# A change to a kernel

A Trainium2 kernel in raw Bass. Each change is traced through the code before it is run; then its result is given, and at the end why.

## The inputs

From the reference program:

~~~python
D_MODEL = 1024
BATCH = 1
SEQ = 1024
DEPTH = 2
DEC_BATCH = 1
DEC_SEQ = 32
PAST_LEN = 512
CHUNK = 64
CONV_W = 4
A_HEADS = 8
A_DK = 128
A_DV = 128
A_QK = A_HEADS * A_DK
A_VW = A_HEADS * A_DV
A_CONV_CH = 2 * A_QK + A_VW
B_HEADS = 16
B_HD = 64
B_W = B_HEADS * B_HD
BAND_CHUNKS = 8
BAND_ROWS = BAND_CHUNKS * CHUNK
MAX_REL = 128
C_HEADS = 8
C_DK = 128
C_DV = 256
C_QK = C_HEADS * C_DK
C_VW = C_HEADS * C_DV
GATE_RANK = 16
GATE_TAU = 16.0
GLA_BLOCK = 16
MEM_LEN = 256
M_HEADS = 4
M_HD = 128
M_W = M_HEADS * M_HD
EPS = 1e-6
L0_SPLITS = (A_CONV_CH, A_HEADS, A_HEADS, A_VW, B_W, B_W, B_W, B_W)
L1_SPLITS = (C_QK, C_QK, C_VW, GATE_RANK, C_VW)
L0_IN = sum(L0_SPLITS)
L1_IN = sum(L1_SPLITS)
kernel_name = 'hybrid_streaming_encoder_step'
~~~

The reference program's inputs, by name, type and shape:

~~~text
x_prompt: float32 [1, 1024, 1024]
x_sample: float32 [1, 32, 1024]
mem_prompt: float32 [1, 256, 1024]
state_l0_gdn_conv: float32 [1, 3, 3072]
state_l0_gdn: float32 [1, 8, 128, 128]
cache_l0_band_k: float32 [1, 512, 16, 64]
cache_l0_band_v: float32 [1, 512, 16, 64]
cache_l0_mem_k: float32 [1, 256, 4, 128]
cache_l0_mem_v: float32 [1, 256, 4, 128]
state_l1_gla: float32 [1, 8, 128, 256]
cache_l1_mem_k: float32 [1, 256, 4, 128]
cache_l1_mem_v: float32 [1, 256, 4, 128]
l0_norm_g: float32 [1024]
l0_w_in: float32 [1024, 8208]
l0_conv_w: float32 [4, 3072]
l0_a_log: float32 [8]
l0_dt_bias: float32 [8]
l0_a_onorm_g: float32 [128]
l0_b_q_g: float32 [64]
l0_b_k_g: float32 [64]
l0_b_rel_bias: float32 [16, 257]
l0_w_out: float32 [2048, 1024]
l0_mnorm_g: float32 [1024]
l0_mem_norm_g: float32 [1024]
l0_w_mkv: float32 [1024, 1024]
l0_mk_g: float32 [128]
l0_w_mq: float32 [1024, 1024]
l0_mq_g: float32 [128]
l0_w_mo: float32 [512, 1024]
l1_norm_g: float32 [1024]
l1_w_in: float32 [1024, 6160]
l1_w_gate_up: float32 [16, 1024]
l1_gate_bias: float32 [1024]
l1_c_onorm_g: float32 [256]
l1_w_out: float32 [2048, 1024]
l1_mnorm_g: float32 [1024]
l1_mem_norm_g: float32 [1024]
l1_w_mkv: float32 [1024, 1024]
l1_mk_g: float32 [128]
l1_w_mq: float32 [1024, 1024]
l1_mq_g: float32 [128]
l1_w_mo: float32 [512, 1024]
~~~

## The kernel

This version passes the check below. Parts that the changes do not touch are left out, as marked.

~~~python
import math
from contextlib import ExitStack
import concourse.bass as bass
from concourse import mybir
F32 = mybir.dt.float32
ACT = mybir.ActivationFunctionType
ALU = mybir.AluOpType
AX = mybir.AxisListType
ds = bass.ds
D = 1024
KD = D // 128
NP, NS = 1024, 32
NTOK = NP + NS
TILES = 9
PAD = TILES * 128
CHUNK = 64
# ... lines 17 to 55 left out
MEM, M_H, M_D = 256, 4, 128
def turn_input(nc, ident, ones, eps, x_in, xT, gain, hT, ahead):
    with ExitStack() as ctx:
        def sb(n, shape):
            return ctx.enter_context(nc.sbuf_tensor("turn_" + n, shape, F32))
# ... lines 61 to 74 left out
        def cols(t):
            return slice(128 * t, 128 * t + rows(t))
        with nc.Block() as block:
# ... lines 78 to 108 left out
            def _(act):
                act.dma_start(g[:, :], gain.rearrange("(k p) -> p k", p=128), allow_slow_non_contiguous=True).then_inc(g_ld, 16)
                act.preload_act_table_set("natural_log_exp_and_others")
                def turned(t):
# ... lines 113 to 115 left out
                    act.activation(xT[:, :, cols(t)], TX[:, t % 2, :, 0:rows(t)], ACT.Copy).then_inc(x_act, 1)
# ... lines 117 to 130 left out
            def _(pool):
                pool.memset(ident[:, :], 0.0).then_inc(cleared, 1)
# ... lines 133 to 136 left out
            def _(dve):
# ... lines 138 to 146 left out
                for t in range(TILES):
# ... lines 148 to 153 left out
                    if t in BY_DVE:
                        dve.wait_ge(x_turned, t + 1)
                        dve.tensor_copy(xT[:, :, cols(t)], TX[:, t % 2, :, 0:r]).then_inc(x_dve, 1)
# ... lines 157 to 165 left out
def gdn(nc, ident, ones, eps, hT, W, w_ld, w_in, conv_w, conv_state, a_log, dt_bias, onorm_g, state_in,
        gate_rows, o_dram, conv_p, conv_s, state_p, state_s, mem, mem_layers, mem_T, xT, xT_dram, OF, S3, ahead):
    with ExitStack() as ctx:
        def sb(name, shape):
            return ctx.enter_context(nc.sbuf_tensor("gdn_" + name, shape, F32))
# ... lines 171 to 181 left out
        U = sb("U", [128, 3, 3 + NP + 3 + CHUNK])
        zraw = sb("zraw", [128, NTOK])
        conv = sb("conv", [128, 3, NP + 3 + CHUNK])
        act3 = sb("act3", [128, 3, PAD])
# ... lines 186 to 188 left out
        dec = xT[:, 0, :].rearrange("p (t n) -> p t n", n=128)
        AT = sb("AT", [128, TILES, 128])
        QK = sb("QK", [128, TILES, 128])
        TT = sb("TT", [128, TILES, 128])
        TI = AT[:, :, CHUNK:128]
        GO = dec[:, :, CHUNK:128]
        eyes = sb("eyes", [128, CHUNK])
# ... lines 196 to 205 left out
        tap = sb("tap", [128, NP + 3 + CHUNK])
# ... lines 207 to 220 left out
        X3 = ctx.enter_context(nc.psum_tensor("gdn_X3", [128, 3, 512], F32))
# ... lines 222 to 228 left out
        pt, px, pb = X3[:, 0, :], X3[:, 1, :], X3[:, 2, :]
        M = [buf[:, 0:KD, :].rearrange("p k n -> p (k n)") for buf in (AT, QK)]
# ... lines 231 to 252 left out
        kk_done, qk_done, at_ok, qk_ok = sem("kk_done"), sem("qk_done"), sem("at_ok"), sem("qk_ok")
# ... lines 254 to 282 left out
        def g3(buf, g):
            return buf[:, 3 * g:3 * g + 3, :]
        def own(buf, g):
            return buf[:, 3 * g:3 * g + 3, 0:CHUNK]
        def p3_own(bank, g):
            return bank[:, g, 0:3 * CHUNK].rearrange("p (t n) -> p t n", t=3)
        def p3(bank, g):
            return bank[:, g, 0:GC].rearrange("p (t n) -> p t n", t=3)
# ... lines 291 to 298 left out
        HALVES = (slice(0, CHUNK), slice(CHUNK, 2 * CHUNK))
        with nc.Block() as block:
            @block.sync
            def _(sp):
                def load_w(n, j, col):
                    sp.dma_start(W[:, j, :, :], w_cols[:, :, ds(col, 128)]).then_inc(w_ld[j], 16)
                def load_gates(n):
                    sp.dma_start(GB[:, 0:CW], gate_rows[ds(n, 1), 0:CW].to_broadcast([128, CW])).then_inc(gb_ld, 16)
                    for a, P in enumerate(HALVES):
                        chunks = gate_rows[ds(n, 1), :].rearrange("o (t a i) -> o t a i", a=2, i=CHUNK)[:, :, a, :]
                        sp.dma_start(GO[P, :, :], chunks.to_broadcast([CHUNK, TILES, CHUNK])).then_inc(gb_ld, 16)
# ... lines 310 to 413 left out
            def _(pe):
                def project(n):
                    m = 0
                    for p, j in enumerate(ORDER):
# ... lines 418 to 443 left out
                def turn_out(h, g):
# ... lines 445 to 449 left out
                    for t in range(3):
                        mm = pe.transpose(P3[:, 2, 128 * t:128 * t + 128], OI[:, 3 * g + t, :], ident[:, :])
                    mm.then_inc(o_turn, 1)
                def head(h, more, before):
# ... lines 454 to 466 left out
                    for g in range(3):
                        for t in range(3):
                            c = 384 * g + 128 * t
                            mm = pe.transpose(X3[:, g, 128 * t:128 * t + 128], act3[:, 1, c:c + 128], ident[:, :])
                        mm.then_inc(k_turn, 1)
                    wait(pe, o_add, h * TILES)
                    for g in range(3):
                        if g == 2:
                            wait(pe, o_fin, h * 3)
                        for t in range(3):
                            for a, P in enumerate(HALVES):
                                k = act3[:, 1, 384 * g + 128 * t + 64 * a:384 * g + 128 * t + 64 * a + 64]
                                mm = pe.matmul(P3[P, g, 64 * t:64 * t + 64], k, k, start=True, stop=True)
                        mm.then_inc(kk_done, 1)
                    fill(FILL["q"])
                    pe.wait_ge(silu, h * 6 + 4)
                    for g in range(3):
                        pe.wait_ge(k_rows, h * 3 + g + 1)
                        for t in range(3):
                            c = 384 * g + 128 * t
                            mm = pe.transpose(X3[:, g, 128 * t:128 * t + 128], act3[:, 0, c:c + 128], ident[:, :])
                        mm.then_inc(q_turn, 1)
                    fill(FILL["qk"])
# ... lines 490 to 498 stand in the diff
                    for g in range(3):
                        pe.wait_ge(qk_ok, h * 3 + g + 1)
                        for t in range(3):
                            c = 384 * g + 128 * t
                            mm = pe.transpose(X3[:, g, 128 * t:128 * t + 128], act3[:, 2, c:c + 128], ident[:, :])
                        mm.then_inc(v_turn, 1)
                    pe.wait_ge(tails_ok, h * 2 + 2)
                    pe.transpose(X3[0:18, 2, GC:GC + 128], tails[:, :], ident[:, :]).then_inc(v_turn, 1)
                    for l in range(1, LEVELS):
                        for g in range(3):
                            pe.wait_ge(masked, h * 18 + 3 * l + g + 1)
                            pe.wait_ge(tm_ok, h * 15 + 3 * (l - 1) + g + 1)
                            for t in range(3):
                                for P in HALVES:
                                    mm = pe.matmul(P3[P, g, 64 * t:64 * t + 64], BT[P, 3 * g + t, 0:64], TM[P, 3 * g + t, 0:64],
                                                   start=True, stop=True)
                            mm.then_inc(v_done, 1)
                        for g in range(3):
# ... lines 517 to 521 left out
                            for t in range(3):
                                for P in HALVES:
                                    mm = pe.matmul(X3[P, g, 64 * t:64 * t + 64], VV[P, 3 * g + t, 0:64], TI[P, 3 * g + t, :],
# ... lines 525 to 528 left out
                    for g in range(3):
# ... lines 530 to 534 left out
                        for t in range(3 * g, 3 * g + 3):
                            mm = pe.matmul(X3[:, g, 128 * (t - 3 * g):128 * (t - 3 * g) + 128], TT[:, t, :], VB[:, t, :],
# ... lines 537 to 542 left out
                    for c in range(N):
                        t, a, P, _ = chunk(c)
# ... lines 545 to 555 left out
                        pe.matmul(X3[:, c % 2, 0:128], WQ[:, t, 2 * a:2 * a + 2, :], state,
# ... lines 557 to 561 left out
                        pe.matmul(X3[:, 2, 0:128], KZ[:, a, t, :], Ub[:, t % 2, :], start=True, stop=True).then_inc(su_done, 1)
                        if ends_tile(c):
# ... lines 564 to 567 left out
                            pe.matmul(P3[:, t % 2, 0:128], QK[:, t, :], Ub[:, t % 2, :], start=True, stop=True).then_inc(o_done, 1)
# ... lines 569 to 577 left out
                def turn_mem(m):
                    pe.wait_ge(m_scaled, m + 1)
                    for r in range(2):
                        wait(pe, m_ok, 2 * (2 * m + r - 1))
                        for k in range(4):
                            c = 512 * r + 128 * k
                            mm = pe.transpose(X3[:, 2 - r, 128 * k:128 * k + 128], M[m][:, c:c + 128], ident[:, :])
# ... lines 585 to 587 left out
                for c, (c0, w) in enumerate(BANKS):
# ... lines 589 to 592 left out
                for n in range(24):
                    mm = pe.transpose(pt[:, 7 * n:7 * n + 7], raw7[:, 128 * n:128 * n + 128], ident[0:7, 0:7])
# ... lines 595 to 604 left out
                for q, (row, p0) in enumerate(((G, 0), (beta, 32), (eg, 0), (egl, 0))):
                    for t in range(TILES):
                        c = (q * TILES + t) * H_A
                        bank = pb if p0 else px
                        mm = pe.transpose(bank[:, c:c + H_A], row[:, 128 * t:128 * t + 128], ident[p0:p0 + H_A, p0:p0 + H_A])
# ... lines 610 to 619 left out
            def _(act):
                def proj_copy(n, m):
# ... lines 622 to 626 left out
                    else:
# ... lines 628 to 633 left out
                        if c0 + w > NP:
                            w = NP - c0
                            act.activation(dst[:, 0:w], pj[:, m % 2, 0:w], ACT.Copy)
                            dst = U[:, j, 6 + NP:6 + NTOK]
                            act.activation(dst, pj[:, m % 2, w:w + NS], ACT.Copy).then_inc(proj_out, 1)
                            return
                    act.activation(dst, pj[:, m % 2, 0:w], ACT.Copy).then_inc(proj_out, 1)
                def mem_copy(i):
# ... lines 642 to 648 left out
                    act.activation(mem_out[m], pj[:, m, :], ACT.Copy).then_inc(mk_out, 1)
                def gates(n, g):
                    act.wait_ge(diffs, n * TILES + 3 * g + 3)
                    act.activation(own(dec, g), own(dec, g), ACT.Exp).then_inc(dec_ok, 1)
                def head(h, more, before):
# ... lines 654 to 663 left out
                    def silu_of(j, sem, value):
                        act.wait_ge(sem, value)
                        act.activation(act3[:, j, 0:NP], conv[:, j, 0:NP], ACT.Silu).then_inc(silu, 1)
                        act.activation(act3[:, j, NP:CW], conv[:, j, NP + 3:], ACT.Silu).then_inc(silu, 1)
# ... lines 668 to 675 left out
                    for g in range(3):
                        act.wait_ge(k_turn, h * 3 + g + 1)
                        act.activation(g3(KR, g), p3(X3, g), ACT.Copy)
                        for t in range(3):
                            s = act.activation(VV[:, 3 * g + t, :], X3[:, g, 128 * t:128 * t + 128], ACT.Square,
# ... lines 681 to 689 left out
                    for g in range(3):
                        act.wait_ge(q_turn, h * 3 + g + 1)
                        for t in range(3):
                            s = act.activation(VV[:, 3 * g + t, :], X3[:, g, 128 * t:128 * t + 128], ACT.Square,
# ... lines 694 to 704 left out
                    for l in range(1, LEVELS):
                        for g in range(3):
# ... lines 707 to 709 left out
                            act.activation(own(VV, g), p3_own(P3, g), ACT.Copy).then_inc(v_out, 1)
                        jobs(steps_at("level", l))
                    for g in range(3):
                        act.wait_ge(w_done, h * 3 + g + 1)
                        act.activation(WQ[:, 3 * g:3 * g + 3, 0:4:3, :],
                                       P3[:, g, 0:GC].rearrange("p (t s n) -> p t s n", t=3, s=2), ACT.Copy).then_inc(w_out, 1)
                    jobs(steps_at("chain", 0))
                    act.wait_ge(q_sq, h * 3 + 3)
                    for c in range(N):
                        t, a, P, X = chunk(c)
                        act.wait_ge(ws_done, h * N + c + 1)
                        act.activation(OI[P, t, :], X3[X, c % 2, 0:128], ACT.Copy).then_inc(inter_ok, 1)
# ... lines 722 to 777 left out
                for m in range(2):
                    act.activation(M[m], M[m], ACT.Copy, scale=mss[:, 1, m:m + 1]).then_inc(m_scaled, 1)
# ... lines 780 to 796 left out
            def _(dve):
# ... lines 798 to 800 left out
                def difference(n, t):
# ... lines 802 to 804 left out
                    dve.scalar_tensor_tensor(dec[:, t, 0:64], GO[:, t, :], gn[:, t:t + 1], causal[:, 0:64],
# ... lines 806 to 814 left out
                def head(h, more, before):
# ... lines 816 to 820 left out
                    for a in range(2):
                        P = slice(64 * a, 64 * a + 64)
                        dve.tensor_copy(cz[P, a, :], tok[P, ds(h, 1), 3, :].rearrange("p o t -> p (o t)")).then_inc(params, 1)
# ... lines 824 to 828 left out
                    n = NP + 3 + CHUNK
                    wait(dve, silu, h * 6)
                    for x, j in enumerate((1, 0)):
# ... lines 832 to 854 left out
                    for g in range(3):
                        dve.wait_ge(kk_done, h * 3 + g + 1)
                        dve.wait_ge(dec_ok, h * 3 + g + 1)
                        for t in range(3 * g, 3 * g + 3):
                            s = dve.scalar_tensor_tensor(AT[:, t, 0:64], P3[:, g, 64 * (t - 3 * g):64 * (t - 3 * g) + 64],
                                                         cc[:, t:t + 1], dec[:, t, 0:64], ALU.mult, ALU.mult)
                        s.then_inc(at_ok, 1)
                    dve.tensor_scalar(negc[:, :], cc[:, :], -1.0, None, ALU.mult).then_inc(k_coef, 1)
                    eye = eyes[:, :].unsqueeze(1).broadcast_to([128, 3, 64])
                    wait(dve, u0_done, h * 3)
                    wait(dve, o_done, h * TILES)
# ... lines 866 to 872 stand in the diff
                        dve.tensor_tensor(g3(TI, g), eye, own(BT, g), ALU.subtract).then_inc(tt_ok, 1)
                    for g in range(3):
                        dve.wait_ge(tt_ok, h * 18 + g + 1)
                        dve.transpose(own(TM, g), g3(TI, g)).then_inc(tm_ok, 1)
                    dve.wait_ge(rk_ok, h * 2 + 2)
                    for g in range(3):
                        dve.wait_ge(v_turn, h * 4 + (g + 1 if g < 2 else 4))
                        dve.tensor_tensor(g3(VB, g), p3(X3, g), by_token(rk, g), ALU.mult).then_inc(vb_ok, 1)
                    wait(dve, st_tail, h * 96)
                    dve.tensor_copy(tailsT[:, :], X3[0:18, 2, GC:GC + 128]).then_inc(tail_out, 1)
                    for l in range(1, LEVELS):
                        for g in range(3):
                            dve.wait_ge(x_done, h * 15 + 3 * (l - 1) + g + 1)
                            if l < LAST:
                                dve.tensor_tensor(g3(TI, g), g3(TI, g), p3_own(X3, g), ALU.subtract).then_inc(tt_ok, 1)
                                dve.wait_ge(tt_ok, h * 18 + 3 * l + g + 1)
                                dve.transpose(own(TM, g), g3(TI, g)).then_inc(tm_ok, 1)
                            else:
                                for P in HALVES:
                                    mm = dve.tensor_tensor(g3(TT, g)[P, :, P], g3(TI, g)[P, :, :], p3_own(X3, g)[P, :, :], ALU.subtract)
# ... lines 893 to 898 left out
                    for g in range(3):
                        dve.wait_ge(u0_done, h * 3 + g + 1)
                        dve.tensor_tensor(g3(CU, g), p3(X3, g), by_token(cc, g), ALU.mult).then_inc(cu_ok, 1)
# ... lines 902 to 913 left out
                    for c in range(N):
                        t, a, P, _ = chunk(c)
# ... lines 916 to 922 left out
                        dve.scalar_tensor_tensor(Ub[P, t % 2, :], X3[P, c % 2, 0:128], negc[P, t:t + 1], CU[P, t, :],
# ... lines 924 to 931 left out
                        dve.scalar_tensor_tensor(dst, src, EG[:, 64 * c + 63:64 * c + 64], X3[:, 2, 0:128],
# ... lines 933 to 961 left out
                last = G[:, :].rearrange("p (c n) -> p c n", n=CHUNK)[:, :, CHUNK - 1:CHUNK].broadcast_to([H_A, PAD // CHUNK, CHUNK])
                step(dve.tensor_tensor(egl[:, :].rearrange("p (c n) -> p c n", n=CHUNK), last,
                                       G[:, :].rearrange("p (c n) -> p c n", n=CHUNK), ALU.subtract))
# ... lines 965 to 968 left out
                for m in range(2):
                    for r in range(2):
                        dve.wait_ge(m_turn, 2 * m + r + 1)
                        for l in range(2):
                            dve.tensor_tensor(mT[l][m][:, 4 * r:4 * r + 4, :], X3[:, 2 - r, :].rearrange("p (k n) -> p k n", k=4),
# ... lines 974 to 981 left out
                dve.memset(QK[:, :, :], 0.0)
# ... lines 983 to 993 left out
            def _(pool):
# ... lines 995 to 998 left out
                pool.memset(fresh[:, :].rearrange("p (c n) -> p c n", n=CHUNK)[:, :, 0:1], 0.0).then_inc(cleared, 1)
                pool.memset(GB[:, CW:PAD], 0.0)
                pool.memset(act3[:, :, CW:PAD], 0.0)
# ... lines 1002 to 1021 left out
                pool.tensor_copy(causal[CHUNK:128, 0:CHUNK], causal[CHUNK:128, CHUNK:128]).then_inc(p_step, 1)
                pool.wait_ge(p_step, 4 + 3 * LEVELS)
                pool.tensor_copy(level[CHUNK:128, :, 0:CHUNK], level[CHUNK:128, :, CHUNK:128]).then_inc(p_step, 1)
                for a, P in enumerate(HALVES):
                    pool.wait_ge(p_step, 5 + 3 * LEVELS + a)
                    pool.tensor_copy(eyes[P, :], ident[P, P]).then_inc(p_step, 1)
                pool.wait_ge(p_step, 7 + 3 * LEVELS)
                def scale_out(h, g):
                    pool.wait_ge(o_rs, h * 3 + g + 1)
                    pool.tensor_tensor(g3(OI, g), g3(OI, g), by_token(rs, g), ALU.mult).then_inc(o_scaled, 1)
# ... lines 1032 to 1037 left out
                def conv_values(n, steps):
                    w = NP + 3 + CHUNK
# ... lines 1040 to 1053 left out
                def head(h, more, before):
# ... lines 1055 to 1062 left out
                    for l in range(LEVELS):
                        mask = level[:, l, 0:CHUNK].unsqueeze(1).broadcast_to([128, 3, CHUNK])
                        for g in range(3):
                            pool.wait_ge(at_ok, h * 3 + g + 1)
# ... lines 1067 to 1070 left out
                            pool.tensor_tensor(own(BT, g), own(AT, g), mask, ALU.mult).then_inc(masked, 1)
                        if l == 1:
                            for g in range(3):
                                pool.wait_ge(k_rows, h * 3 + g + 1)
                                pool.tensor_tensor(g3(KE, g), g3(KR, g), by_token(cur[:, 1, :], g), ALU.mult).then_inc(ke_ok, 1)
                        elif l == 2:
                            pool.wait_ge(eg_ok, h + 1)
                            pool.wait_ge(silu, h * 6 + 4)
                            for g in range(3):
                                pool.tensor_tensor(WQ[:, 3 * g:3 * g + 3, 1:3, :].rearrange("p t s n -> p t (s n)"),
                                                   act3[:, 0, 384 * g:384 * g + 384].rearrange("p (t n) -> p t n", t=3),
                                                   EG[:, 384 * g:384 * g + 384].rearrange("p (t n) -> p t n", t=3),
                                                   ALU.mult).then_inc(qg_ok, 1)
                        elif l in (3, 4):
                            a = l - 3
                            for g in range(3):
                                pool.tensor_tensor(g3(KZ[:, a, :, :], g), g3(KR, g), by_token(cz[:, a, :], g), ALU.mult).then_inc(kz_ok, 1)
# ... lines 1088 to 1109 left out
BAND = 9 * CHUNK
WINDOW = BAND + CHUNK
# ... lines 1112 to 1116 left out
def band_weights(W, w_ld, w_in):
    w_cols = w_in.rearrange("(k p) n -> p k n", p=128)
    return [(W[:, BAND_SLOT[j], :, :], w_cols[:, :, c:c + 128], w_ld[j]) for j, c in enumerate(BAND_COL)]
def band(nc, ident, ones, eps, hT, W, w_ld, w_in, q_g, k_g, rel_bias, cache_k, cache_v, bias_rows,
# ... lines 1121 to 1123 left out
    with ExitStack() as ctx:
        def sb(n, shape):
            return ctx.enter_context(nc.sbuf_tensor("band_" + n, shape, F32))
# ... lines 1127 to 1238 left out
        with nc.Block() as block:
            @block.sync
            def _(sp):
# ... lines 1242 to 1274 left out
                def follow_values(n, p, more):
                    evicted(sp, n, place["ko", 0])
                    evicted(sp, n, place["ko", 1])
                    cols = ds(n * 128, 128)
                    sp.dma_start(k_p[:, cols].rearrange("(m p) d -> p m d", p=128), KO[:, 0:4, :]).then_inc(st_k, 16)
                    sp.dma_start(k_s[:, cols], KO[0:NS, 4, :]).then_inc(st_k, 16)
# ... lines 1281 to 1285 left out
                    sp.dma_start(v_p[:, cols].rearrange("(m p) d -> p m d", p=128), VT[p][:, 4:8, :]).then_inc(st_v, 16)
                    sp.dma_start(v_s[:, cols], VT[p][0:NS, 8, :]).then_inc(st_v, 16)
# ... lines 1288 to 1465 left out
            def _(act):
# ... lines 1467 to 1481 left out
                def take(n, p, m):
# ... lines 1483 to 1485 left out
                    if kind in FAST:
# ... lines 1487 to 1493 left out
                        act.activation(fast_place(target(p, x), UNITS_OF[u], kind), src[:, 0:fast_width(UNITS_OF[u], kind)],
                                       ACT.Copy).then_inc(act_out, 1)
# ... lines 1496 to 1509 left out
                    elif kind == "ko":
                        wait(act, st_k, n * 32)
                        act.activation(KO[0:NS, 4, :], src[0:NS, 0:128], ACT.Copy).then_inc(act_out, 1)
                    elif kind == "ck":
                        wait(act, s_done, (n - 1) * ROUNDS)
                        act.activation(CK[p][:, :], src, ACT.Copy).then_inc(act_out, 1)
                    else:
# ... lines 1517 to 1520 left out
                        act.activation(VT[p][:, t0:t1, :], src[:, 0:128 * (t1 - t0)].rearrange("p (t n) -> p t n", n=128),
                                       ACT.Copy).then_inc(act_out, 1)
# ... lines 1523 to 1554 left out
                def pair(n, p, more):
# ... lines 1556 to 1570 left out
                    def copy_turned(v):
# ... lines 1572 to 1575 left out
                        act.activation(ET[:, e, 0:128 * nb].rearrange("p (b n) -> p b n", b=nb)[:, :, 0:r],
                                       PT[:, 0:128 * nb].rearrange("p (b n) -> p b n", b=nb)[:, :, 0:r], ACT.Copy).then_inc(et_a, 1)
# ... lines 1578 to 1846 left out
        mm = pe.matmul(bank[:, 0:w], left(name, k), right(name, k, unit[0], w),
                       start=name in ("P1", "P5", "P2") and k == 0, stop=k == FAST_K - 1, skip_group_check=True)
# ... lines 1849 to 1867 left out
def fast_copy(act, pj, out, unit, g, name, done, copied):
    act.wait_ge(done, g * 7 + FAST.index(name) + 1)
    act.activation(fast_place(out, unit, name), pj[:, fast_bank(unit, name), 0:fast_width(unit, name)], ACT.Copy).then_inc(copied, 1)
# ... lines 1871 to 1927 left out
def gla(nc, ident, ones, eps, hT, W, w_ld, w_in, w_up, gate_bias, onorm_g, state_in, o_dram, state_p, state_s,
# ... lines 1929 to 1931 left out
    with ExitStack() as ctx:
        def sb(n, shape):
            return ctx.enter_context(nc.sbuf_tensor("gla_" + n, shape, F32))
# ... lines 1935 to 1950 left out
        KP, E1, QS = tmp[:, 0, :], tmp[:, 1, :], tmp[:, 1, :]
# ... lines 1952 to 1957 left out
        KK = sb("KK", [128, TILES, 3, CHUNK])
        AT = sb("AT", [128, TILES, 128])
        CB = AT[:, :, :].rearrange("p t n -> p (t n)")[:, 0:CW]
        KT = sb("KT", [128, TILES, 128])
# ... lines 1962 to 1973 left out
        X = ctx.enter_context(nc.psum_tensor("gla_X", [128, 3, 512], F32))
        PP = ctx.enter_context(nc.psum_tensor("gla_PP", [128, 512], F32))
        O = ctx.enter_context(nc.psum_tensor("gla_O", [128, 2, 512], F32))
        Xf = X[:, :, :].rearrange("p b n -> p (b n)")
        FB = [b[:, 0:DV_C + RANK] for b in (pj[:, 0, :], pj[:, 1, :], X[:, 0, :], X[:, 1, :], X[:, 2, :], PP, O[:, 0, :], O[:, 1, :])]
        PB = [X[:, 2, 0:DV_C], PP[:, 0:DV_C]]
# ... lines 1980 to 1990 left out
        qg_ok, kg_ok, kp_ok, kx_ok, qs_ok = sem("qg_ok"), sem("kg_ok"), sem("kp_ok"), sem("kx_ok"), sem("qs_ok")
        at_done, at_ok, kt_done, kt_ok = sem("at_done"), sem("at_ok"), sem("kt_done"), sem("kt_ok")
# ... lines 1993 to 2002 left out
        ROUNDS = [(PP, (0, 1)), (X[:, 2, :], (2, 3)), (O[:, 0, :], (4, 5)), (O[:, 1, :], (6, 7)), (PP, (8,))]
# ... lines 2004 to 2010 left out
        def by_chunk(buf):
            return buf[:, 0:CW].rearrange("p (c n) -> p c n", n=CHUNK)
        def pairs(buf):
            return buf[:, 0:NP].rearrange("p (t u n) -> p t u n", u=2, n=CHUNK)
        def cols(t):
            return slice(128 * t, 128 * t + 128)
# ... lines 2017 to 2039 left out
        with nc.Block() as block:
            @block.sync
            def _(sp):
# ... lines 2043 to 2053 left out
                def head(h):
                    sp.wait_ge(g_done, h + 1)
                    load_gate(h + 1)
                    for p, pair in enumerate(PAIR):
# ... lines 2058 to 2114 left out
            def _(pe):
                def first_values():
                    pe.wait_ge(w_ld[SLOT["q"]], 16)
                    pe.wait_ge(w_ld[SLOT["k"]], 16)
                    for half in (0, 1):
                        for m in range(FIRST_WAVE):
                            for k in range(half * FAST_K, half * FAST_K + FAST_K):
                                mm = pe.matmul(FB[m], hT[:, k, cols(FIRST_TILES[m])], Wfirst[:, k, :], start=k == 0, stop=k == KD - 1)
                            mm.then_inc(first_done if half else first_half, 1)
                    for m in range(FIRST_WAVE, TILES):
                        wait(pe, first_out, m - len(FB) + 1)
                        for k in range(KD):
                            mm = pe.matmul(FB[m % len(FB)], hT[:, k, cols(FIRST_TILES[m])], Wfirst[:, k, :], start=k == 0, stop=k == KD - 1)
# ... lines 2128 to 2146 left out
                def turn_values(h, r):
# ... lines 2148 to 2155 left out
                    for i, t in enumerate(tiles):
                        for v in range(2):
                            at = DV_C * i + 128 * v
                            mm = pe.transpose(bank[:, at:at + 128], vT[:, v, cols(t)], ident[:, :])
                    mm.then_inc(v_turn, 1)
                def head(h, more, turned=True):
# ... lines 2162 to 2179 left out
                    wait(pe, s_ok, h * TILES)
                    if turned:
                        pe.wait_ge(v_ok, h * 5)
                    for c, (c0, w) in enumerate(BANKS):
                        mm = pe.matmul(X[:, c, 0:w], wgc[:, :], lrT[:, c0:c0 + w], start=True, stop=True)
                    mm.then_inc(g_done, 1)
                    fill(start - lead)
                    pe.wait_ge(qg_ok, h + 1)
# ... lines 2188 to 2208 stand in the diff
                        pe.wait_ge(o_nrm, h * 3 + g + 1)
                        if g == 0:
                            pe.wait_ge(kt_ok, h * 3 + 3)
                            pe.wait_ge(at_ok, h * 3 + 3)
                        for v in range(2):
                            if g:
                                pe.wait_ge(o_fin, h * 6 + 2 * (g - 1) + v + 1)
                            for t in range(3 * g, 3 * g + 3):
                                c = 128 * (t - 3 * g)
                                mm = pe.transpose(X[:, v, c:c + 128], OR[:, t, 128 * v:128 * v + 128], ident[:, :])
                            mm.then_inc(ot_done, 1)
                    for t in range(TILES):
                        if t == 0:
                            pe.wait_ge(kt_ok, h * 3 + 3)
                        if t >= 2:
                            pe.wait_ge(s_ok, h * TILES + t - 1)
                        pe.matmul(PB[t % 2], KT[:, t, :], V[:, t, :], start=True, stop=True).then_inc(p_done, 1)
                        fill(per_tile // 2)
                        if t == 0:
                            pe.wait_ge(at_ok, h * 3 + 3)
# ... lines 2229 to 2234 left out
                        mm = pe.matmul(o, AT[:, t, :], V[:, t, :], start=True, stop=t == 0)
                        if t:
# ... lines 2237 to 2243 left out
                            mm = pe.matmul(o, QS[:, cols(t)], src, start=False, stop=True)
# ... lines 2245 to 2249 left out
                            turn_out(1)
                    for _ in steps:
                        pass
                    turn_out(2)
                def turn_lr():
                    for c, (c0, w) in enumerate(BANKS):
                        for a in range(0, w, 128):
                            r = min(128, w - a)
# ... lines 2258 to 2263 stand in the diff
                        turn_lr()
                head(0, True, False)
                with pe.Fori(1, H_C - 1) as h:
                    head(h, True)
                head(H_C - 1, False)
            @block.scalar
            def _(act):
                def take(n, p, u, name):
# ... lines 2272 to 2280 left out
                def values_out(h, r):
# ... lines 2282 to 2287 left out
                    act.activation(V[:, tiles[0]:tiles[0] + nt, :], bank[:, 0:DV_C * nt].rearrange("p (t n) -> p t n", t=nt),
                                   ACT.Copy).then_inc(v_ok, 1)
                def head(h, more, turned=True):
# ... lines 2291 to 2327 left out
                    wait(act, kp_ok, h * 1)
                    wait(act, kx_ok, h * 1)
                    wait(act, qs_ok, h * 1)
                    act.activation(FC[:, :, :], LC[:, :, :], ACT.Exp, scale=1.0 / TAU).then_inc(fc_ok, 1)
                    jobs(40)
                    projected(act, h, 1)
                    wait(act, o_fin, h * 6)
                    act.activation(zs[:, :, :], zraw[:, :, :], ACT.Silu).then_inc(z_ok, 1)
                    act.preload_act_table_set("natural_log_exp_and_others")
                    jobs(START)
                    for g in range(3):
# ... lines 2339 to 2345 stand in the diff
                        if t == 0:
                            wait(act, ot_done, h * 6)
                            wait(act, o_nrm, h * 3)
                        act.activation(OR[:, t, :], O[:, t % 2, 0:DV_C], ACT.Copy).then_inc(o_out, 1)
                        if t == 0:
                            act.wait_ge(kp_ok, h + 1)
                            wait(act, o_rs, h * 6)
                        else:
# ... lines 2354 to 2371 left out
                for m, x in enumerate(FIRST_TILES):
                    act.wait_ge(first_done, m + 1)
                    act.activation(lr[:, x, :], FB[m % len(FB)][:, DV_C:DV_C + RANK], ACT.Copy)
                    act.activation(V[:, x, :], FB[m % len(FB)][:, 0:DV_C], ACT.Copy).then_inc(first_out, 1)
# ... lines 2376 to 2386 left out
            def _(dve):
# ... lines 2388 to 2403 left out
                def head(h, more, last_projected=False):
# ... lines 2405 to 2425 left out
                    mid, last = by_chunk(CB)[:, :, MID], by_chunk(CB)[:, :, CHUNK - 1]
                    dve.tensor_tensor(by_chunk(lg), by_chunk(CB), mid.unsqueeze(2).broadcast_to([128, NC, CHUNK]),
# ... lines 2428 to 2445 left out
                    dve.tensor_tensor(KK[:, 0:8, 0:3:2, :], pairs(raw[:, 1, :]), pairs(E2), ALU.mult).then_inc(kg_ok, 1)
                    dve.tensor_tensor(KK[:, 8, 0, 0:NS], raw[:, 1, NP:NTOK], E2[:, NP:NTOK], ALU.mult).then_inc(kg_ok, 1)
                    dve.wait_ge(kg_ok, h * 2 + 2)
                    dve.wait_ge(fc_ok, h + 1)
                    dve.tensor_tensor(KK[:, 0:8, 1, :], KK[:, 0:8, 0, :], FC[:, 2, 0:8].unsqueeze(2).broadcast_to([128, 8, CHUNK]),
                                      ALU.mult).then_inc(kx_ok, 1)
                    jobs(44 if more else 24)
                    dve.tensor_tensor(pairs(KP), KK[:, 0:8, 0:3:2, :],
                                      FC[:, 1, 0:NCH].rearrange("p (t u) -> p t u", u=2).unsqueeze(3).broadcast_to([128, 8, 2, CHUNK]),
                                      ALU.mult)
                    dve.tensor_scalar(KP[:, NP:NTOK], KK[:, 8, 0, 0:NS], FC[:, 1, NCH:NC], None, ALU.mult).then_inc(kp_ok, 1)
                    jobs(start if more else 32)
# ... lines 2458 to 2464 stand in the diff
                        if not more:
                            dve.wait_ge(e_done, 4 * g + 4)
                        elif g == 0:
                            wait(dve, st_o, h * 32)
                        dst = OF if more else hT[:, 6:8, 0:NTOK]
                        for v in range(2):
                            dve.wait_ge(ot_done, h * 6 + 2 * g + v + 1)
                            c0, c1 = 384 * g, min(384 * g + 384, NTOK)
                            dve.scalar_tensor_tensor(dst[:, v, c0:c1], X[:, v, 0:c1 - c0], onorm[:, v:v + 1], zs[:, v, c0:c1],
# ... lines 2474 to 2509 left out
                for i, (_, p, u, name) in enumerate(sorted(ends_of(FAST_DVE))):
# ... lines 2511 to 2521 left out
            def _(pool):
# ... lines 2523 to 2525 left out
                pool.memset(fresh[:, :].rearrange("p (c n) -> p c n", n=CHUNK)[:, :, 0:1], 0.0).then_inc(masks, 1)
# ... lines 2527 to 2533 left out
                pool.memset(KK[:, 8, :, :], 0.0).then_inc(cleared, 1)
# ... lines 2535 to 2538 left out
                def head(h):
# ... lines 2540 to 2543 left out
                    pool.tensor_tensor(by_chunk(QS), by_chunk(QG), FC[:, 0, :].unsqueeze(2).broadcast_to([128, NC, CHUNK]),
# ... lines 2545 to 2581 left out
def early_steps(pe, pj, free, features, o_ld, W, order, w_ld, added, done, first=8):
    for i, (n, c) in enumerate(EARLY):
# ... lines 2584 to 2606 left out
def finish_layer(nc, l, ident, ones, eps, hT, Wb, late_ld, rest_ld, w_out, w_mq, w_mo, mnorm_g, mq_g, o_dram,
# ... lines 2608 to 2610 left out
    with ExitStack() as ctx:
        def sb(n, shape):
            return ctx.enter_context(nc.sbuf_tensor(f"fin{l}_{n}", shape, F32))
# ... lines 2614 to 2618 left out
        KT = sb("KT", [128, 2, M_H, MEM])
# ... lines 2620 to 2661 left out
        k_turn, kt_ok, c_ok = sem("k_turn"), sem("kt_ok"), sem("c_ok")
# ... lines 2663 to 2690 left out
        def cols(t):
            return slice(128 * t, 128 * t + rows(t))
# ... lines 2693 to 2708 left out
        with nc.Block() as block:
            @block.sync
            def _(sp):
# ... lines 2712 to 2726 left out
                for i, gain in enumerate(gains):
# ... lines 2728 to 2745 left out
                for r, kv in enumerate((kv_prompt, kv_sample)):
# ... lines 2747 to 2766 left out
            def _(pe):
                def turn_keys(r, b):
# ... lines 2769 to 2772 left out
                    wait(pe, kt_ok, 2 * r + b)
                    for i in range(2):
                        for m in range(2):
                            at = 256 * i + 128 * m
                            mm = pe.transpose(ps[:, 6, at:at + 128], raw[:, m, 256 * b + 128 * i:256 * b + 128 * i + 128], ident[:, :])
# ... lines 2778 to 2841 left out
                def sum_squares(i):
                    w = PARTS[i // M_H][1]
                    pe.wait_ge(q_sq, i + 1)
                    if i < 2:
                        pe.wait_ge(kt_ok, 4)
# ... lines 2847 to 2984 left out
            def _(act):
# ... lines 2986 to 3029 left out
                for i in range(12):
# ... lines 3031 to 3038 left out
                    act.activation(raw[:, i % 2, 0:w], ps[:, i % 3, 0:w], ACT.Copy).then_inc(q_raw, 1)
# ... lines 3040 to 3044 left out
                def take(i):
# ... lines 3046 to 3048 left out
                    if kind == "z":
                        act.wait_ge(z_done, 4 * c + x + 1)
                        act.activation(ZS[:, x, part_of(c)], src, ACT.Copy).then_inc(z_out, 1)
# ... lines 3052 to 3080 left out
                def copy_turned(u):
# ... lines 3082 to 3085 left out
                    act.activation(ET[:, u % 2, :, :, 0:r], ps[:, 2 + u % 2, :].rearrange("p (m i n) -> p m i n", m=2, i=2)[:, :, :, 0:r],
                                   ACT.Copy).then_inc(et_ok, 1)
# ... lines 3088 to 3099 left out
                else:
                    for t in range(TILES):
                        act.wait_ge(y_turn, t + 1)
                        act.activation(yS[t][0:rows(t), 0:512], ps[0:rows(t), 2 * (t % 3), :], ACT.Copy).then_inc(y_a, 1)
            @block.vector
            def _(dve):
                dve.memset(lns[:, :], -0.5 * math.log(M_D)).then_inc(c_ok, 1)
                def keys_out(n):
                    dve.wait_ge(k_turn, n + 1)
                    r, b = n // 2, n % 2
                    dve.tensor_copy(KT[:, r, 2 * b:2 * b + 2, :], ps[:, 6, :].rearrange("p (h n) -> p h n", h=2)).then_inc(kt_ok, 1)
# ... lines 3111 to 3226 left out
                for b, (n, r) in enumerate(BLOCKS):
# ... lines 3228 to 3238 left out
                    if b == 0:
                        dve.wait_ge(ks_sq, 1)
                        dve.tensor_reduce(kss[:, 0, :], k_sq.rearrange("p (h d) -> p h d", d=M_D), AX.X, ALU.add).then_inc(ks_sum, 1)
# ... lines 3242 to 3342 left out
def hybrid_streaming_encoder_step(nc, x_prompt, x_sample, mem_prompt, state_l0_gdn_conv, state_l0_gdn,
# ... lines 3344 to 3362 left out
    with ExitStack() as ctx:
        ident = ctx.enter_context(nc.sbuf_tensor("ident", [128, 128], F32))
        hT = ctx.enter_context(nc.sbuf_tensor("hT", [128, KD, PAD], F32))
# ... lines 3366 to 3374 left out
        with nc.sbuf_tensor("o_last", [128, PAD], F32) as o_last, nc.sbuf_tensor("S3", [128, 3, 128], F32) as S3:
            with nc.sbuf_tensor("x_kept", [128, KD, PAD], F32) as x_kept:
# ... lines 3377 to 3419 left out
~~~

## The check

Each version is built for the chip and then run in the instruction-level simulator with its race detector on. The run must end, and the outputs must be finite and agree with the reference within bounds. A version can fail by a data race, a semaphore race, a deadlock, NaN or inf, wrong values, a read of memory that it has not written, or a refusal by the build. The simulator fills memory that was never written with NaN and refuses most reads of bytes that still belong to an earlier tile.

## Change 1, to the kernel above

~~~diff
--- before.py
+++ after.py
@@ -490,9 +490,10 @@
                     for g in range(3):
                         pe.wait_ge(q_sq, h * 3 + g + 1)
                         for t in range(3):
-                            c = 384 * g + 128 * t
-                            mm = pe.matmul(X3[:, g, 128 * t:128 * t + 128], act3[:, 1, c:c + 128], act3[:, 0, c:c + 128],
-                                           start=True, stop=True)
+                            for a, P in enumerate(HALVES):
+                                c = 384 * g + 128 * t + 64 * a
+                                mm = pe.matmul(X3[P, g, 64 * t:64 * t + 64], act3[:, 1, c:c + 64], act3[:, 0, c:c + 64],
+                                               start=True, stop=True)
                         mm.then_inc(qk_done, 1)
                     fill(FILL["v"])
                     pe.wait_ge(silu, h * 6 + 6)
@@ -866,7 +867,7 @@
                     for g in range(3):
                         dve.wait_ge(qk_done, h * 3 + g + 1)
                         for P in HALVES:
-                            mm = dve.tensor_tensor(g3(QK, g)[P, :, P], p3(X3, g)[P, :, P], own(dec, g)[P, :, :], ALU.mult)
+                            mm = dve.tensor_tensor(g3(QK, g)[P, :, P], p3_own(X3, g)[P, :, :], own(dec, g)[P, :, :], ALU.mult)
                         mm.then_inc(qk_ok, 1)
                     for g in range(3):
                         dve.wait_ge(masked, h * 18 + g + 1)
@@ -2188,21 +2189,19 @@
                     pe.wait_ge(kx_ok, h + 1)
                     pe.wait_ge(y_ok, h + 1)
                     for g in range(3):
-                        if g:
-                            pe.wait_ge(at_ok, h * 3 + g)
                         for t in range(3 * g, 3 * g + 3):
                             c = 128 * (t - 3 * g)
                             q = [QG[:, 128 * t + 64 * u:128 * t + 64 * u + 64] for u in range(2)]
-                            pe.matmul(X[0:CHUNK, 0, c:c + 64], KK[:, t, 0, :], q[0], start=True, stop=True)
-                            pe.matmul(X[CHUNK:128, 0, c + 64:c + 128], KK[:, t, 2, :], q[1], start=True, stop=True)
-                            mm = pe.matmul(X[0:CHUNK, 0, c + 64:c + 128], KK[:, t, 1, :], q[1], start=True, stop=True)
+                            pe.matmul(X[0:CHUNK, g, c:c + 64], KK[:, t, 0, :], q[0], start=True, stop=True)
+                            pe.matmul(X[CHUNK:128, g, c + 64:c + 128], KK[:, t, 2, :], q[1], start=True, stop=True)
+                            mm = pe.matmul(X[0:CHUNK, g, c + 64:c + 128], KK[:, t, 1, :], q[1], start=True, stop=True)
                         mm.then_inc(at_done, 1)
-                        pe.wait_ge(kp_ok, h + 1)
-                        if g:
-                            pe.wait_ge(kt_ok, h * 3 + g)
+                    pe.wait_ge(kp_ok, h + 1)
+                    for g in range(3):
+                        pe.wait_ge(at_ok, h * 3 + g + 1)
                         for t in range(3 * g, 3 * g + 3):
                             c = 128 * (t - 3 * g)
-                            mm = pe.transpose(X[:, 1, c:c + 128], KP[:, cols(t)], ident[:, :])
+                            mm = pe.transpose(X[:, g, c:c + 128], KP[:, cols(t)], ident[:, :])
                         mm.then_inc(kt_done, 1)
                         fill(per_group)
                     def turn_out(g):
@@ -2258,6 +2257,7 @@
                             t = (c0 + a) // 128
                             mm = pe.transpose(X[0:RANK, c, a:a + r], lr[0:r, t, :], ident[0:r, 0:r])
                     mm.then_inc(lr_turn, 1)
+                pe.matmul(X[:, 2, 0:384], ident[:, :], hT[:, 0, 0:384], start=True, stop=True)
                 first_values()
                 for i, _ in enumerate(project(0, 1)):
                     if i + 1 == FAST_LEN:
@@ -2339,7 +2339,7 @@
                         jobs(START + PER_GROUP * g)
                         act.wait_ge(kt_done, h * 3 + g + 1)
                         wait(act, p_done, h * TILES)
-                        act.activation(KT[:, 3 * g:3 * g + 3, :], X[:, 1, 0:384].rearrange("p (t n) -> p t n", t=3), ACT.Copy).then_inc(kt_ok, 1)
+                        act.activation(KT[:, 3 * g:3 * g + 3, :], X[:, g, 0:384].rearrange("p (t n) -> p t n", t=3), ACT.Copy).then_inc(kt_ok, 1)
                     for t in range(TILES):
                         jobs(START + 3 * PER_GROUP + PER_TILE * t + PER_TILE // 2)
                         act.wait_ge(o_done, h * TILES + t + 1)
@@ -2458,7 +2458,7 @@
                     for g in range(3):
                         jobs(start + per_group * g)
                         dve.wait_ge(at_done, h * 3 + g + 1)
-                        dve.tensor_tensor(AT[:, 3 * g:3 * g + 3, :], X[:, 0, 0:384].rearrange("p (t n) -> p t n", t=3),
+                        dve.tensor_tensor(AT[:, 3 * g:3 * g + 3, :], X[:, g, 0:384].rearrange("p (t n) -> p t n", t=3),
                                           seen[:, :].unsqueeze(1).broadcast_to([128, 3, 128]), ALU.mult).then_inc(at_ok, 1)
                     def gate(g):
                         dve.wait_ge(z_ok, h + 1)
~~~

### Trace

1. Hunks in order.
 - gdn PE: the q·k product, one 128x128 matmul per tile, becomes two 64x64 matmuls into `X3[P, g, 64 * t:64 * t + 64]`; `qk_done` is still incremented once per g.
 - gdn DVE: the reader of that product changes from `p3(X3, g)[P, :, P]` to `p3_own(X3, g)[P, :, :]`; it writes `QK`.
 - gla PE: score matmuls move from bank 0 to bank g of `X`. `KP` transposes move from bank 1 to bank g in a second loop. The waits on `at_ok` `h * 3 + g` and `kt_ok` `h * 3 + g` go, and `at_ok` `h * 3 + g + 1` arrives.
 - gla PE: a new matmul of `ident` and `hT[:, 0, 0:384]` into `X[:, 2, 0:384]` before `first_values()`.
 - gla ACT: the `KT` copy reads `X[:, g, 0:384]`.
 - gla DVE: the `AT` product reads `X[:, g, 0:384]`.

2. gdn values. For g=0, t=0, a=0 the stationary is `act3[:, 1, 0:64]`, the moving operand `act3[:, 0, 0:64]`, and the output partitions 0–63, columns 0–63. For a=1 both operands are columns 64–127 and the output is partitions 64–127, columns 0–63. For g=2, t=2, a=1, c = 768+256+64 = 1088, ending at 1152 = `PAD`, in bounds. These are exactly the two diagonal blocks that the old reader took through `[P, :, P]`. `p3_own` views columns 0–191 as three runs of 64, so slot t holds columns 64t to 64t+63. Both sides match. The destination `g3(QK, g)[P, :, P]` and `own(dec, g)[P, :, :]` are [64, 3, 64], as is the new operand. There is one PSUM input, and every operand starts at the same partition, 0 or 64.

3. gdn flags and order. Does `start=True` on the six matmuls of a bank harm one another? Each is a complete group. The Trainium skill's PSUM page says that the flag clears bits and not data, so finished results stay. The bank was freed by `pe.wait_ge(q_sq, h * 3 + g + 1)`, unchanged, and the v transposes still wait for `qk_ok`. Unwritten columns keep q data, which the new view never reads: it stops at column 192 and each half was written in full. Closed.

4. gla scores across banks, head 0. PE issues groups 0, 1, 2 into banks 0, 1, 2, and `at_done` goes 1, 2, 3. DVE waits for 1, 2, 3 and reads bank g. Only one engine increments `at_done`, and the Trainium skill says that matmuls complete in program order, so a wait for g+1 names group g. While DVE reads bank 0, PE writes bank 1 or 2: no bank is shared.

5. Were banks 1 and 2 free before the scores? The gate matmul `X[:, c, 0:w]` already writes all three. Its consumers lead to `QG` and `KK` over all tokens, and PE waits for `qg_ok`, `kx_ok` and `y_ok` before group 0. The exact gate reader is left out, but `by_chunk(lg)` is formed over all columns of `CB`, so a `KK` or `QG` result follows the whole gate. The previous head's state products in `PB[0]`, bank 2, are closed by `wait(pe, s_ok, h * TILES)`. Turned values in `X[:, 2, :]` are closed by `pe.wait_ge(v_ok, h * 5)`, ahead of the gate.

6. Transposes. For g=0 PE waits `at_ok` 1, then overwrites bank 0; for g=1, 2 and bank 1; for g=2, 3 and bank 2. `kp_ok` now precedes all of them. The removed `at_ok` wait guarded reuse of bank 0 between score groups, and the removed `kt_ok` wait reuse of bank 1 between transposes; neither reuse remains. ACT takes bank g after `kt_done` g+1. DVE may then be reading bank g+1, a different bank.

7. Who reuses the banks next? `turn_out(0)` writes `X[:, v, ...]`, banks 0 and 1, after `kt_ok` `h * 3 + 3`. `PB[0]` = `X[:, 2, 0:DV_C]` at t=0 waits for the same value. Bank 2 is now a transposes bank, and that wait covers its last reader.

8. Can the regrouping deadlock with the job pacing? DVE runs `jobs(start + per_group * g)` before each group. The fill before the loop shows `fill(start - lead)`; the rest of the lead is in left-out lines. PE after the scores needs `at_ok` 1, which DVE gives after `jobs(start)`, as before. PE then transposes group 0 and fills `per_group`, so DVE's `jobs(start + per_group)` can finish and give `at_ok` 2. PE then does group 1 and fills again; `at_ok` 3 follows, and group 2. ACT's `jobs(START + PER_GROUP * g)` sees the same sequence. Does `kp_ok` depend on any score? DVE issues `KP` before its `AT` loop from `KK` and `FC`, so no. No cycle.

9. `AT` shares bytes with `CB`. Group 1's `at_done` no longer follows `kp_ok` on PE. DVE itself issues the `AT` writes after its `KP` ops, and already wrote group 0 before any such wait; the `CB` readers printed are DVE ops upstream of `kx_ok`, which PE waits for. The alias adds no new exposure.

10. The unwritten quarter. Scores never write `X[CHUNK:128, g, c:c + 64]`, yet DVE multiplies it by the mask `seen`; a NaN times zero stays NaN. Bank 0 and bank 1 get full-partition gate data over 512 columns each head. Bank 2 gets only the gate's remainder: 1056-1024 = 32 columns, or 64 if the padded width is used. Group 2 needs columns 0–63, 128–191 and 256–319 there. `FB[4]` = `X[:, 2, 0:DV_C + RANK]` writes 256+16 = 272 columns. Columns 272–319 of partitions 64–127 would be unwritten at head 0.

11. The added matmul fills `X[:, 2, 0:384]` on all 128 partitions, closing that gap. Are its operands ready? `hT` is read by `first_values` with only weight waits before it, so it comes complete from an earlier block, and `ident` likewise. The moving width is 384 and the output is 1536 bytes, inside one bank. Later `start=True` matmuls clear bits but leave data, so the finite values persist. `FB[4]`'s overwrite follows on the same engine in order. For heads 1 to `H_C - 1` the previous head's group 2 transpose has written all 384 columns with finite data, so the quarter remains finite and the mask removes it.

12. A correction to step 10: bank 0's stale quarter also has cleared bits when read, since the `X[CHUNK:128, ...]` matmul in the same quadrants uses `start=True`. Bits steer accumulation only, not engine reads, so this changes nothing for banks 1 and 2.

13. Forecast: no ordering, value or resource fault follows from the printed lines. The riskiest new access is DVE's read of `X[64:128, 2, 256:320]` in head 0, closed by `pe.matmul(X[:, 2, 0:384], ident[:, :], hT[:, 0, 0:384], start=True, stop=True)`. The remaining doubt lies in the left-out gate readers and job lists. A pass is expected.

Verdict before the run: it passes the check (chance of passing: 88 in 100).

### Result

The version passed the check. It also gave the right result on a Trainium2 chip.

## Why change 1 passed

A near version read memory that it had not written, or went out of bounds:

~~~text
RuntimeError: Attempt to read data for psum tensor gla_X (id: 13) accessed memory that's potentially conflicting with
  - fin0_ps (line 2629, 
~~~

From that version to this one:

~~~diff
--- before.py
+++ after.py
@@ -2258,4 +2258,5 @@
                             mm = pe.transpose(X[0:RANK, c, a:a + r], lr[0:r, t, :], ident[0:r, 0:r])
                     mm.then_inc(lr_turn, 1)
+                pe.matmul(X[:, 2, 0:384], ident[:, :], hT[:, 0, 0:384], start=True, stop=True)
                 first_values()
                 for i, _ in enumerate(project(0, 1)):
~~~

The fragile place is DVE's `AT` product in the first head. It reads all 128 partitions of `X[:, g, 0:384]`, but the score matmuls never write `X[CHUNK:128, g, c:c + 64]`. The original product read only bank 0, where the gate matmul `X[:, c, 0:w]` writes all 128 partitions over a width set by `BANKS`, which is not printed. Now group 2 reads bank 2.

The gate's width in bank 2 is not printed either; `FB[4]` covers `DV_C + RANK` = 272 columns. The skipped block of the last tile is columns 256 to 319, so, unless the gate reaches past column 271, columns 272 to 319 on partitions 64 to 127 had no writer in this block before that read.

The near version lacks only the added matmul, and its message refuses a read of `gla_X` that meets bytes of `fin0_ps`, an earlier tensor. The message names no engine or column, so those columns are the likely ones. `pe.matmul(X[:, 2, 0:384], ident[:, :], hT[:, 0, 0:384], start=True, stop=True)` writes the whole range first. The PSUM page says a later `first_mm` clears bits, not data, so the values stay until the mask `seen` removes them.

The deciding rule, no read of bytes still belonging to an earlier tile, comes from the check and the message. The near version's effect on a chip was not run.

The trace in hindsight. Steps 10 and 11 decided it: the unwritten block in bank 2, then the added matmul that covers it. The recount agrees: 256 + 16 = 272, and the last skipped block is 256 to 319, leaving 48 columns, or fewer if the gate is wider than 272 there. Step 10 foresaw NaN, while the near run was stopped earlier by a refused read.

Step 10 states gate widths of 512 columns and a remainder of 32 or 64 as facts, and no printed line gives them.

Steps 5 and 8 rested on the left-out gate reader and job lists, step 9 partly on left-out `CB` readers, and step 10 on the unseen gate width. The pass settles the ordering doubts for the simulator, and the chip run gave the right result; neither shows the gate width.

To carry over. When a masked full-width read is moved to another PSUM bank, list the blocks that its matmuls skip and find, for the first trip, who wrote them in that bank; a mask applied after the read does not excuse reading them.
